# A change to a kernel

A Trainium2 kernel in Tile. Each change is traced through the code before it is run; then its result is given, and at the end why.

## The inputs

From the reference program:

~~~python
D_MODEL = 1024
BATCH = 1
SEQ = 256
DEPTH = 2
D_CONV_A = 512
CONV_A_WIDTH = 3
D_CONV_B = 512
CONV_B_WIDTH = 31
N_HEADS = 16
HEAD_DIM = 64
D_ATTN = N_HEADS * HEAD_DIM
BLOCK_Q = 128
N_GROUPS = 4
EXPERTS_PER_GROUP = 8
N_EXPERTS = N_GROUPS * EXPERTS_PER_GROUP
TOP_K = 2
D_EXPERT = 512
ROW_CHUNK = 256
LN_EPS = 1e-5
DEEPNORM_ALPHA = (2 * DEPTH) ** 0.25
DEEPNORM_BETA = (8 * DEPTH) ** -0.25
N_EVEN = (DEPTH + 1) // 2
N_ODD = DEPTH // 2
D_IN_EVEN = 3 * D_CONV_A + 2 * D_CONV_B
D_MIX_EVEN = D_CONV_A + D_CONV_B
N_HEADS_2 = D_MODEL // HEAD_DIM
MOBA_HEADS = N_HEADS_2 // 2
DIL_HEADS = N_HEADS_2 - MOBA_HEADS
MOBA_BLOCK = 256
MOBA_TOPK = 3
MOBA_QCHUNK = 16
DIL_PAIRS = ((128, 1), (512, 4), (2048, 16))
DIL_BLOCK = 128
NSA_HEADS = N_HEADS_2
NSA_GROUPS = 4
NSA_HPG = NSA_HEADS // NSA_GROUPS
NSA_CMP_LEN = 32
NSA_CMP_STRIDE = 16
NSA_CMP_HIDDEN = 2 * HEAD_DIM
NSA_SEL_BLOCK = 64
NSA_SEL_TOPN = 16
NSA_WINDOW = 512
NSA_WIN_BLOCK = 128
NSA_QCHUNK = 32
def setup_inputs(seed=0):
    out = dict(first_inputs(seed))
    for name, value in second_inputs(seed + 1).items():
        if name != "x":
            out[name + "_2"] = value
    return out
def setup_inputs(seed=0):
    import zlib
    import numpy as np
    out = dict(_drawn_inputs(seed))
    spreads = {}
    factors = {'even_conv_b_bias': 4.733,
     'even_norm_b_b': 8.0,
     'router_group_b': 8.0,
     'router_expert_b': 7.54,
     'norm_mix_2': 8.0,
     'norm_ffn_2': 5.122,
     'norm_ple_2': 200.0,
     'qn_moba_2': 8.0,
     'kn_moba_2': 8.0,
     'qn_dil_2': 8.0,
     'kn_dil_2': 8.0,
     'qn_nsa_2': 8.0,
     'kn_cmp_2': 88.179,
     'kn_slc_2': 8.0,
     'kn_win_2': 8.0,
     'cmp_k_pos_2': 8.0,
     'cmp_k_b1_2': 64.0,
     'cmp_k_b2_2': 170.788,
     'cmp_v_pos_2': 23.47,
     'cmp_v_b1_2': 200.0,
     'cmp_v_b2_2': 64.0}
    for name, (base, spread) in spreads.items():
        noise = np.random.default_rng([zlib.crc32(name.encode()), seed]).standard_normal(out[name].shape)
        drawn = base * np.exp(spread * noise) if base else spread * noise
        out[name] = jnp.asarray(drawn.astype(out[name].dtype))
    for name, factor in factors.items():
        out[name] = (out[name] * factor).astype(out[name].dtype)
    return out
~~~

## The kernel

This version passes the check below. Parts that the changes do not touch are left out, as marked.

~~~python
import heapq
from collections import deque
from contextlib import ExitStack
import numpy as np
import concourse.bass as bass
import concourse.tile as tile
from concourse import mybir
from concourse._compat import with_exitstack
F32 = mybir.dt.float32
F32R = mybir.dt.float32r
BF = mybir.dt.bfloat16
I32 = mybir.dt.int32
AF = mybir.ActivationFunctionType
OP = mybir.AluOpType
AX = mybir.AxisListType
PSUM = bass.MemoryType.PSUM
DRAM = bass.MemoryType.DRAM
SEQ = 256
# ... lines 19 to 52 left out
def tile_kernel(ctx: ExitStack, tc: tile.TileContext, A, out, first=0, last=9):
    nc = tc.nc
    V, S, G, T, Q = nc.vector, nc.scalar, nc.gpsimd, nc.tensor, nc.sync
    NA, NB, NC, ND = 7, 6, 4, 3
    const = ctx.enter_context(tc.tile_pool(name="const", bufs=1))
    sm = ctx.enter_context(tc.tile_pool(name="sm", bufs=2))
# ... lines 59 to 63 left out
    def bank():
        return psum.tile([128, 512], F32, name="ps", tag="ps")
# ... lines 66 to 186 left out
    for i, sh, cut in halves:
# ... lines 188 to 264 left out
    def vector_loads(vr):
        lo, hi = (0 if first < 4 else 8), (14 if last > 3 else 8)
# ... lines 267 to 282 left out
        G.affine_select(trib, ones_t, [[1, 128]], OP.is_gt, 0.0, base=0, channel_multiplier=-1)
# ... lines 284 to 288 left out
        G.iota(iot, [[1, 32]], base=1, channel_multiplier=0, allow_small_or_imprecise_dtypes=True)
    jdent = None
    if last > 3:
        qgain = const.tile([128, 8], F32, name="qgain")
# ... lines 293 to 326 left out
        ps = bank()
        for _ in range(n if first < 4 else 0):
            T.matmul(ps, onesb, onesb[:, None, :].to_broadcast([128, 4, 128]), start=True, stop=True)
    def mm3(ps, lh, ll, rh, rl, start, stop, **kw):
        T.matmul(ps, lh, rh, start=start, stop=False, **kw)
        T.matmul(ps, lh, rl, start=False, stop=False, **kw)
        T.matmul(ps, ll, rh, start=False, stop=stop, **kw)
    def feat_unit(xh, xl, opening=False):
        ps = bank()
# ... lines 336 to 349 left out
        ps = bank()[:, 0:256]
# ... lines 351 to 355 left out
        ps = bank()
# ... lines 357 to 371 left out
        V.tensor_scalar(t, src, scale, eps, op0=OP.mult, op1=OP.add)
        r = sm.tile([128, n], F32, name=name + "r")
        G.tensor_tensor(out=r, in0=t, in1=expo[:, :n], op=OP.pow)
# ... lines 375 to 384 left out
    class Rows:
        def __init__(self, c):
            self.c = c
            self.st = sm.tile([128, 2, 6], F32, name="lnst")
            self.src = [x[:, c, n * 512:(n + 1) * 512] for n in range(2)]
        def add(self, n, ps):
# ... lines 391 to 412 left out
        ps = bank()
# ... lines 414 to 444 left out
    def conv_mix():
        mp = rt["pool"]
        with tc.tile_pool(name="cm", bufs=1, reuse_waits="tile") as cp:
# ... lines 448 to 525 left out
            for i in range(2):
                pc = feat_unit(xh, xl)
                sc = cp.tile([128, 2, SEQ], F32, name="sc", tag="sg")
# ... lines 529 to 699 left out
    def moe(layer):
        stage = 2 * layer + 1
        with tc.tile_pool(name="wd", bufs=ND, reuse_waits="tile") as wd, \
                tc.tile_pool(name="mg", bufs=2, reuse_waits="tile") as mg:
# ... lines 704 to 737 left out
            def weigh(g):
# ... lines 739 to 745 left out
                S.activation(dwt.rearrange("p a b -> p (a b)"), ps, AF.Copy)
# ... lines 747 to 768 left out
            def down(e):
# ... lines 770 to 782 left out
                for c in range(4):
                    S.activation(y4s[q][32 * ee:32 * ee + 32, c * 256:(c + 1) * 256], pd[32 * c:32 * c + 32, 0:256],
                                 AF.Copy)
# ... lines 786 to 801 left out
            def row_norm(t, n):
                q = slice(n * 512, (n + 1) * 512)
                for j, op in ((0, OP.mult), (1, OP.add)):
                    ps = bank()
                    T.matmul(ps, ident[0:2, j:j + 1].to_broadcast([2, 128]), t[0:2, q], start=True, stop=True)
                    for c in range(2):
                        V.tensor_tensor(out=x[:, c, q], in0=x[:, c, q], in1=ps, op=op)
            def overflow():
                pos, wt = rt["pos"], rt["wt"]
                rv = nc.values_load(rt["flag"], min_val=0, max_val=SEQ)
                with tc.If(rv > CAP):
# ... lines 813 to 817 left out
                    xt = [hl.tile([128, 4, SEQ], F32, name="xt", tag="h") for _ in range(2)]
# ... lines 819 to 826 left out
                    with tc.For_i(0, NE, 1) as ei:
# ... lines 828 to 830 left out
                        for j in range(4):
# ... lines 832 to 838 left out
                            for n in range(2):
                                Q.dma_start(wdt, wdv[:, j, n * 512:(n + 1) * 512])
                                for c in range(2):
                                    T.matmul(py, hh[:, c * 128:(c + 1) * 128], wdt, start=True, stop=True)
                                    o = x[:, c, n * 512:(n + 1) * 512]
                                    V.scalar_tensor_tensor(o, py, wcol[:, c, :], o, op0=OP.mult, op1=OP.add)
            gathered(0, 0, rt["first"])
            early = None
            if last > 3 and layer == 0:
                early = block2_consts(*[hl.tile([128, D], F32, name="consts", tag="l") for _ in range(2)])
# ... lines 849 to 886 left out
            dst = [x[:, c, :] for c in range(2)] if last == stage or stage == 1 else \
                [hl.tile([128, D], F32, name="xn", tag="h") for _ in range(2)]
# ... lines 889 to 916 left out
    def stick_mix():
        with tc.tile_pool(name="st", bufs=1, reuse_waits="tile") as cp, \
                tc.tile_pool(name="stw", bufs=2, reuse_waits="tile") as cw:
            xh, xl, yh, yl = take_c()
            identb = cp.tile([128, 128], BF, name="identb")
            G.affine_select(identb, ones_t, [[-1, 128]], OP.is_equal, 0.0, base=0, channel_multiplier=1)
            neg = cw.tile([128, 128], F32, name="neg", tag="kt", bufs=1)
            G.memset(neg, -BIG)
            negb = cp.tile([128, 128], BF, name="negb")
            G.affine_select(negb, neg, [[-1, 128]], OP.is_ge, 0.0, base=0, channel_multiplier=1)
            none = cp.tile([128, 1], F32R, name="none")
            G.memset(neg, -1.0)
            G.tensor_copy(none, neg[:, 0:1])
# ... lines 930 to 937 stand in the diff
                vs = [turned(c, kq) for kq in range(2)]
                warm(5 if c == 0 else 8)
                xf = [cw.tile([128, 4, 128], F32, name="xf", tag=t, bufs=3 if c else 1)
                      for t in (("sp", "sp") if c else ("vt", "kt"))]
                for i in range(4):
                    S.activation(xf[0][:, i, :], vs[0][:, i, :], AF.Identity, scale=g(i), bias=b(i))
                    V.tensor_scalar(xf[1][:, i, :], vs[1][:, i, :], g(4 + i), b(4 + i), op0=OP.mult, op1=OP.add)
                for kq in range(2):
                    s = (slice(None), slice(4 * kq, 4 * kq + 4), slice(c * 128, (c + 1) * 128))
                    S.activation(xh[s], xf[kq], AF.Copy)
                    (V if c else G).tensor_tensor(out=xl[s], in0=xf[kq], in1=xh[s].bitcast(F32), op=OP.subtract)
            split_to(here[0] + 3)
            gb = []
            def end_load(name, n):
                gb.append(cp.tile([128, 512], F32, name="gb"))
                Q.dma_start(gb[-1], flat(A[name], n * 512, [[0, 128], [1, 512]]))
            def end_norm(n, op):
                v = x[:, :, n * 512:(n + 1) * 512]
                V.tensor_tensor(out=v, in0=v, in1=gb[-1][:, None, :].to_broadcast([128, 2, 512]), op=op)
            end_load("ln_ffn_g", 0)
            for i, (n, name, op) in enumerate(((0, "ln_ffn_g", OP.mult), (0, "ln_ffn_b", OP.add),
                                               (1, "ln_ffn_g", OP.mult), (1, "ln_ffn_b", OP.add))):
                if i:
                    later(3 * i + 9, lambda name=name, n=n: end_load(name, n))
                later(3 * i + 11, lambda n=n, op=op: end_norm(n, op))
            later(5, rt["prep"])
            def zmm(o, l, r, start=False, stop=False):
                T.matmul(o, l, r, start=start, stop=stop, skip_group_check=True)
# ... lines 966 to 1004 stand in the diff
                    po = bank()
                    for i in range(2):
# ... lines 1007 to 1017 stand in the diff
                for n, f in STICK:
                    for m in range(2):
# ... lines 1020 to 1029 stand in the diff
                ps = tok_unit(xh, xl)
                vt = cw.tile([128, 2, 256], F32, name="vt", bufs=1)
                V.tensor_copy(vt.rearrange("p a b -> p (a b)"), ps)
                attn(hg, qt, kt, vt)
            give_c(3)
            mixer_out(yh, yl, 1)
    xt2 = x.rearrange("p c d -> p (c d)").rearrange("p (k t) -> p k t", k=8)
    class Norm:
        def __init__(self, pool, tag, i, late):
            self.pool, self.g = pool, fv(NORM + i)
            self.squares = {2: (0,), 4: (1, 2, 3)} if late else {u + 1: (u,) for u in range(4)}
            self.h = pool.tile([128, 8, SEQ], F32R, name="xh", tag=tag + "h")
            self.l = pool.tile([128, 8, SEQ], F32R, name="xl", tag=tag + "l")
            self.sum = pool.tile([128, SEQ], F32, name="ssum")
        def put(self, u, alone=False):
            if u < 4:
                for k in (2 * u, 2 * u + 1):
                    if alone and u % 2:
                        V.tensor_scalar(self.h[:, k, :], xt2[:, k, :], self.g(k), None, op0=OP.mult)
                    else:
                        S.activation(self.h[:, k, :], xt2[:, k, :], AF.Copy, scale=self.g(k))
# ... lines 1051 to 1056 left out
            for v in self.squares.get(u, ()):
                sq = self.pool.tile([128, 2, SEQ], F32, name="sq", bufs=2)
                S.activation(sq, xt2[:, 2 * v:2 * v + 2, :], AF.Square)
                if v == 0:
                    G.tensor_tensor(out=self.sum, in0=sq[:, 0, :], in1=sq[:, 1, :], op=OP.add)
                elif v == 3:
                    self.sums = [self.sum, sq[:, 0, :], sq[:, 1, :]]
                else:
                    for m in range(2):
                        G.tensor_tensor(out=self.sum, in0=self.sum, in1=sq[:, m, :], op=OP.add)
# ... lines 1067 to 1075 left out
        def spread(self):
            self.rb = self.pool.tile([128, SEQ], F32, name="rb")
            ps = bank()
            for c in range(2):
                rc = self.pool.tile([128, 128], F32, name="rc", bufs=2)
                V.tensor_copy(rc, self.r[:, c:c + 1].to_broadcast([128, 128]))
                T.transpose(ps[:, c * 128:(c + 1) * 128], rc, ident)
            S.activation(self.rb, ps[:, 0:256], AF.Copy)
    def enter(norm):
        g, b = fv(LN_FFN_G + 1), fv(LN_FFN_B + 1)
        rows_ = rt.get("rows")
        if rows_ is None:
            rows_ = [hl.tile([128, D], F32, name="xn", tag="l") for _ in range(2)]
# ... lines 1089 to 1091 left out
        for c in range(2):
            vs = [turned(c, kq, rows_) for kq in range(2)]
            warm(8)
            for j in range(8):
# ... lines 1096 to 1099 left out
                elif k < 4:
                    S.activation(o, v, AF.Identity, scale=g(k), bias=b(k))
                else:
                    V.tensor_scalar(o, v, g(k), b(k), op0=OP.mult, op1=OP.add)
        for u in range(5):
            norm.put(u, True)
    def leave(u, pool):
        ps = bank()
# ... lines 1108 to 1113 left out
        S.activation(o[:, 0, :], v[:, 0, :], AF.Copy)
# ... lines 1115 to 1117 left out
    def add_unit(u, ps, nxt):
        V.tensor_tensor(out=xt2[:, 2 * u:2 * u + 2, :], in0=xt2[:, 2 * u:2 * u + 2, :],
                        in1=ps.rearrange("p (m t) -> p m t", m=2), op=OP.add)
        nxt(u)
    def feat_out(yh, yl, nxt):
        pss = [bank() for _ in range(4)]
        def part(u, h, l, c0, ks):
            for m in range(2):
                q = slice(c0 + m * 128, c0 + m * 128 + 128)
                for i, k in enumerate(ks):
# ... lines 1128 to 1145 left out
    def head_norm(pool, ps, norm, name):
# ... lines 1147 to 1150 left out
        V.tensor_reduce(out=ss, in_=sq.rearrange("p (c h d) -> p c h d", c=2, h=4), axis=AX.X, op=OP.add)
        V.tensor_tensor(out=ss, in0=ss, in1=norm.rq[:, :, None].to_broadcast([128, 2, 4]), op=OP.mult)
        V.tensor_scalar(ss, ss, RMS_EPS, None, op0=OP.add)
        rr = sm.tile([128, 2, 4], F32, name="hrs")
        G.tensor_tensor(out=rr, in0=ss, in1=expo[:, 0:8].rearrange("p (c h) -> p c h", c=2), op=OP.pow)
        o = pool.tile([128, 2, 256], F32, name=name, tag="tk", bufs=2)
        def scale():
            V.tensor_tensor(out=rr, in0=rr, in1=norm.r[:, :, None].to_broadcast([128, 2, 4]), op=OP.mult)
            for c in range(2):
                V.tensor_tensor(out=o[:, c, :].rearrange("p (h d) -> p h d", h=4), in0=v[:, c],
                                in1=rr[:, c, :, None].to_broadcast([128, 4, 64]), op=OP.mult)
        return o, scale
    def turn_heads(o, perm, swap):
        ps = bank()
        for m in range(2):
            for c in range(2):
# ... lines 1167 to 1175 stand in the diff
            S.activation(o[:, c, :], ps[:, c * 256:(c + 1) * 256], AF.Copy, scale=r[:, c:c + 1])
        return o
    def bias_load(dst, which, h0, n):
        for hf in range(2):
            S.dma_start(dst[:, :, hf * 128:(hf + 1) * 128],
                        flat(lines, (which * 16 + h0) * 512 + (1 - hf) * 128, [[1, 128], [512, n], [1, 128]]))
    PARTS = ((256, 128), (0, 256))
    class Pair:
        def __init__(self, pool, scores, starts, biases, gate, values):
            self.pool, self.scores, self.starts, self.biases = pool, scores, starts, biases
            self.gate, self.values = gate, values
        def a(self):
# ... lines 1188 to 1191 left out
            for r in range(2):
                for c, (a, n) in enumerate(PARTS):
                    V.tensor_tensor_reduce(out=s[:, r, a:a + n], in0=banks[r][:, self.starts[c]:self.starts[c] + n],
                                           in1=self.biases[r][:, 0:n], scale=1.0, scalar=3e38, op0=OP.add,
                                           op1=OP.min, accum_out=m[:, r, c:c + 1])
            for r in range(2):
                for c, (a, n) in enumerate(PARTS):
                    S.activation(s[:, r, a:a + n], s[:, r, a:a + n], AF.Exp, scale=-1.0, bias=m[:, r, c:c + 1],
                                 accum_out=l[:, r, c:c + 1])
        def b(self):
            l, s = self.l, self.s
            V.reciprocal(l, l)
            if self.gate is not None:
                V.tensor_tensor(out=l, in0=l, in1=self.gate, op=OP.mult)
            for r in range(2):
                for c, (a, n) in enumerate(PARTS):
                    V.tensor_scalar(s[:, r, a:a + n], s[:, r, a:a + n], l[:, r, c:c + 1], None, op0=OP.mult)
        def c(self):
            o = self.p = self.pool.tile([128, 2, 384], F32, name="pT", bufs=2)
            for r in range(2):
                pt = bank()
                for i, a in enumerate((256, 128, 0)):
                    T.transpose(pt[:, i * 128:(i + 1) * 128], self.s[:, r, a:a + 128], jdent)
                S.activation(o[:, r, :], pt[:, 0:384], AF.Copy)
        def d(self):
            self.values(self.p)
    def pv(po, vt, fs, p, start, stop, **kw):
        for i in range(2):
            for r in range(2):
                q = slice(64 * r, 64 * r + 64)
                if i == 0:
                    T.matmul(po[q, 0:256], vt[:, 0, fs[r]], p[:, r, 0:256], start=start, stop=False, **kw)
                else:
                    T.matmul(po[q, 128:256], vt[:, 1, fs[r]], p[:, r, 256:384], start=False, stop=stop, **kw)
    def heads_out(yh, yl, k, po):
        S.activation(yh[:, k, :], po[:, 0:256], AF.Copy)
        V.tensor_tensor(out=yl[:, k, :], in0=po[:, 0:256], in1=yh[:, k, :].bitcast(F32), op=OP.subtract)
# ... lines 1229 to 1249 stand in the diff
                        heads_out(yh, yl, 2 * hg + m, po)
                    t = Pair(cw, scores, (256, 0), [bias[:, 2 * m + r, :] for r in range(2)], None, values)
                    n = m + (hg < 3)
                    later(1 + n, t.a)
                    later(2 + n, t.b)
                    later(4 + n, t.c)
                    later(5 + n, t.d)
            later(2, cur.stats)
            if sl:
                later(8, sl["go"])
            def bias_of(hg):
                bias = cw.tile([128, 4, 256], F32, name="bias")
                bias_load(bias, 0, 4 * hg, 4)
                return bias
            bias = bias_of(0)
            for hg in range(4):
                dil = hg // 2
# ... lines 1267 to 1273 stand in the diff
                kt = cw.tile([128, 2, 256], F32, name="kT")
                def turn_k(kn=kn, kt=kt, dil=dil):
                    S.activation(kt, turn_heads(kn, ident, True), AF.Copy, scale=qgain[:, 3 + dil:4 + dil])
                later(2 + (hg < 3), turn_k)
                vt = scaled_values(cw, tok_unit(xh, xl), cur.r, "vt")
                attn(hg, kt, vt, bias)
                if hg < 3:
                    bias = bias_of(hg + 1)
# ... lines 1282 to 1284 left out
    def ffn(cp, cw, i, cur, nxt, extra):
        xh, xl = cur.h, cur.l
        acc = [bank() for _ in range(4)]
        act = {}
        def down(f, after=None):
            ah, al = act.pop(f)
            if after:
                hs = [half(), half(2)]
                for u in range(4):
                    for m in range(2 * u, 2 * u + 2):
                        q = slice(m * 128, (m + 1) * 128)
# ... lines 1296 to 1302 left out
            for k in range(2):
                h, l = half()
                for m in range(8):
                    q = slice(m * 128, (m + 1) * 128)
# ... lines 1307 to 1313 left out
        for f in range(NF):
# ... lines 1315 to 1317 left out
            rbv = cur.rb[:, None, :].to_broadcast([128, 2, SEQ])
            a = cw.tile([128, 2, SEQ], F32, name="act")
# ... lines 1320 to 1325 left out
            ah = cw.tile([128, 2, SEQ], F32R, name="ah")
            al = cw.tile([128, 2, SEQ], F32R, name="al")
            S.activation(ah, a, AF.Copy)
# ... lines 1329 to 1335 left out
    class Ple:
# ... lines 1337 to 1340 left out
        def turn(self):
# ... lines 1342 to 1346 left out
            self.h = self.pool.tile([128, 2, SEQ], F32R, name="ph")
            self.l = self.pool.tile([128, 2, SEQ], F32R, name="pl")
            v = ps.rearrange("p (k t) -> p k t", k=2)
            S.activation(self.h, v, AF.Copy)
            V.tensor_tensor(out=self.l, in0=v, in1=self.h.bitcast(F32), op=OP.subtract)
        def project(self):
            self.pp = self.pool.tile([128, 8, SEQ], F32, name="pp")
            hs = [half(), half(2)]
            for u in range(4):
                ps = bank()
                for m in range(2):
                    q = slice((2 * u + m) * 128, (2 * u + m + 1) * 128)
# ... lines 1359 to 1361 left out
                S.activation(self.pp[:, 2 * u:2 * u + 2, :], ps.rearrange("p (m t) -> p m t", m=2), AF.Copy)
    def ple(cp, cw, pl, cur, nxt):
# ... lines 1364 to 1368 left out
        def gate(k, ps):
            g = gs[k] = cw.tile([128, SEQ], F32, name="act")
            V.tensor_tensor(out=g, in0=cur.rb, in1=ps, op=OP.mult)
            S.activation(g, g, AF.Sigmoid)
        def finish(k):
            g, o = gs.pop(k), xt2[:, k, :]
            V.tensor_tensor(out=g, in0=g, in1=pl.pp[:, k, :], op=OP.mult)
            V.tensor_tensor(out=o, in0=o, in1=g, op=OP.add)
# ... lines 1377 to 1384 left out
            if k:
                finish(k - 1)
            on_pool[0] = k % 2 == 1
            tick()
        on_pool[0] = False
        finish(7)
        nx(4)
    def nsa_mix(bp, sl, cur, nxt):
# ... lines 1393 to 1401 stand in the diff
            cb = cp.tile([128, 2, 16, 16], F32, name="cb")
            kst = cp.tile([128, 4, 272], F32, name="kst")
            kwt = cp.tile([128, 4, 256], F32, name="kwt")
            vc = cp.tile([128, 4, 64], F32, name="vc")
            gate = cp.tile([128, 2, 16, 3], F32, name="gate")
            pc = [cp.tile([128, 2, 4, 32], F32, name=f"pc{i}") for i in range(2)]
            for i in range(2):
                G.memset(pc[i], 0.0)
            G.memset(cb[:, :, 15, :], BIG)
# ... lines 1411 to 1416 left out
            def pairs(n, t):
                kp = cw.tile([128, 5, 128], F32, name="kp" + n, tag="sS", bufs=3)
                G.memset(kp[:, 4, :], 0.0)
                v = turn_heads(t, ident, False).rearrange("p m (t b) -> p b m t", b=2)
                for q in range(2):
                    S.activation(kp[0:64, q:4:2, :], v[64 * q:64 * q + 64, 0], AF.Copy)
# ... lines 1423 to 1427 left out
            def hidden(n):
# ... lines 1429 to 1434 left out
                V.tensor_tensor(out=b1[n], in0=b1[n], in1=ps[:, 60:61], op=OP.add)
                hid[n] = cp.tile([128, 4, 32], F32, name="hid" + n)
                G.memset(hid[n], 0.0)
                S.activation(hid[n][:, :, 0:15], ps[:, 0:60].rearrange("p (g c) -> p g c", g=4),
                             AF.Gelu_apprx_tanh, bias=b1[n])
            def cmp_k():
# ... lines 1441 to 1443 left out
                V.tensor_tensor(out=kc, in0=ps[:, 0:64], in1=b2["k"], op=OP.add)
# ... lines 1445 to 1449 left out
                V.tensor_scalar(kcd, kc[:, None, :].to_broadcast([128, 2, 64]), rr, None, op0=OP.mult)
                kept["kcd"] = kcd
            def cmp_k2():
                ps = bank()
                T.transpose(ps[:, 0:128], kept["kcd"].rearrange("p a d -> p (a d)"), ident)
                V.tensor_scalar(kst[:, :, 256:272], ps[:, 0:128].rearrange("p (g c) -> p g c", g=4)[:, :, 0:16],
                                qgain[:, 5:6], None, op0=OP.mult)
            def cmp_v0():
                kept["hd4"] = cw.tile([128, 4, 4, 32], F32, name="hd4", tag="pT", bufs=2)
                V.tensor_copy(kept["hd4"], hid["v"][:, :, None, :].to_broadcast([128, 4, 4, 32]))
            def cmp_v():
# ... lines 1461 to 1465 left out
                V.tensor_tensor(out=vc, in0=ps[:, 0:256].rearrange("p (g d) -> p g d", g=4),
                                in1=b2["v"][:, None, :].to_broadcast([128, 4, 64]), op=OP.add)
            def bias_of(g):
                bias = cw.tile([128, 4, 256], F32, name="bias")
# ... lines 1470 to 1472 left out
            for n in ("k", "v"):
                t = scaled_values(cw, tok_unit(xh, xl), cur.r, "ct", tag="tk")
# ... lines 1475 to 1480 left out
            for j, dst in enumerate((kst, kwt)):
                kn, ks = head_norm(cw, tok_unit(xh, xl), cur, "kn")
                later(1, ks)
                def turn_k(j=j, dst=dst, kn=kn):
                    ps = turn_heads(kn, ident, True)
                    for q in range(2):
                        gn = qgain[64 * q:64 * q + 64, 6 + j:7 + j]
                        S.activation(dst[0:64, q:4:2, 0:256], ps[64 * q:64 * q + 64], AF.Copy, scale=gn)
# ... lines 1489 to 1493 left out
            def gates():
# ... lines 1495 to 1497 left out
                for c in range(2):
                    S.activation(rc[:, c, :], ps[:, c * 48:(c + 1) * 48], AF.Sigmoid, scale=cur.r[:, c:c + 1])
            def gates2():
                ps = bank()
                T.matmul(ps[:, 0:96], jdent, rc.rearrange("p c n -> p (c n)"), start=True, stop=True)
                V.tensor_copy(gate.rearrange("p c h b -> p (c h b)"), ps[:, 0:96])
            def gate_unit():
# ... lines 1505 to 1508 left out
                S.activation(gt[64:112], ps[64:112, 0:256].rearrange("p (c t) -> p c t", c=2), AF.Copy)
                tick()
                later(1, gates)
                later(2, gates2)
            steps = []
            def step():
                i = step.n
                step.n += 1
                for j, f in ((i, "a"), (i - 1, "b"), (i - 2, "c"), (i - 3, "d")):
                    if 0 <= j < len(steps):
# ... lines 1519 to 1550 stand in the diff
                def values(p, m, b):
                    if b == "s":
                        st["po", m] = bank()
                    po = st["po", m]
                    pv(po, vals[b == "w"], [f, f], p, b == "s", False)
                    if (m, b) == (1, "s"):
                        cmp2()
                    if b == "w":
                        for r in range(2):
                            hh = 2 * m + r
                            T.matmul(po[64 * r:64 * r + 64, 0:256], vc[32 * hh:32 * hh + 32, g, :],
                                     st["pct"][32 * hh:32 * hh + 32, :], start=False, stop=True)
                        heads_out(yh, yl, 2 * g + m, po)
                def cmp1():
                    scm = st["scm"]
# ... lines 1566 to 1568 left out
                    V.tensor_tensor(out=scm, in0=scm, in1=mn[:, :, :, None].to_broadcast([128, 4, 2, 16]),
                                    op=OP.subtract)
                    S.activation(scm, scm, AF.Exp, scale=-1.0)
                    st["cmp"] = True
                def cmp1b():
                    scm = st["scm"]
                    l = sm.tile([128, 4, 2], F32, name="cl")
                    V.tensor_reduce(out=l, in_=scm, axis=AX.X, op=OP.add)
# ... lines 1577 to 1582 left out
                    for i in range(2):
                        V.tensor_tensor(out=pcg[:, 1 - i, :, 0:16], in0=scm[:, :, i, :],
                                        in1=l[:, :, i, None].to_broadcast([128, 4, 16]), op=OP.mult)
                def cmp2():
                    ps = bank()
                    for c in range(2):
                        T.transpose(ps[:, c * 128:(c + 1) * 128], pc[g % 2][:, c].rearrange("p h c -> p (h c)"), jdent)
                    pct = cw.tile([128, 256], F32, name="pct", bufs=1)
                    S.activation(pct, ps[:, 0:256], AF.Copy)
                    st["pct"] = pct
                for m, b in ((0, "s"), (1, "s"), (0, "w"), (1, "w")):
                    def scores(m=m, b=b):
                        if (m, b) == (1, "w"):
                            cmp1b()
                        return slc(m) if b == "s" else win(m)
                    steps.append(Pair(cw, scores, (272, 0) if b == "s" else (256, 0),
                                      [bias[:, 2 * m + r, :] for r in range(2)], gate_of(m, 1 if b == "s" else 2),
# ... lines 1600 to 1606 stand in the diff
                qs, turn_q = q_unit(g)
                later(2, qs)
                later(3, turn_q)
            for j in range(2):
                vals.append(scaled_values(cp, tok_unit(xh, xl), cur.r, f"val{j}"))
                later(1, step)
            on_pool[0] = True
            for g in (2, 3):
                qs, turn_q = q_unit(g)
# ... lines 1616 to 1618 left out
                qs()
# ... lines 1620 to 1631 left out
    def small_loads(pool):
        sl = {n: {} for n in ("pos", "w2", "b1", "b2")}
        todo = []
        for n in ("k", "v"):
            for key, shape, src in (("pos", [16, 128], A[f"cmp_{n}_pos_2"][0].rearrange("(l b) d -> l (b d)", b=2)),
# ... lines 1637 to 1639 left out
                sl[key][n] = pool.tile(shape, F32, name="c" + key + n)
                todo.append((sl[key][n], src))
# ... lines 1642 to 1644 left out
        sl["go"] = go
        return sl
    def second_block():
        nonlocal jdent, sm
        with tc.tile_pool(name="b2", bufs=1, reuse_waits="tile") as bp, tc.tile_pool(name="sm2", bufs=2) as sm:
            jdent = bp.tile([128, 128], F32, name="jdent")
            G.affine_select(jdent, ones_t, [[1, 128]], OP.is_equal, 0.0, base=-127, channel_multiplier=1)
# ... lines 1652 to 1666 left out
            if first > 3:
                with tc.tile_pool(name="b2c", bufs=1) as cp:
# ... lines 1669 to 1673 left out
            sl = small_loads(bp) if last >= 7 else None
            if s0 > 4 and sl:
                sl["go"]()
            if s0 == 4:
                cur = ab_mix(bp, cur, nxt(4), sl)
            for i, base in ((0, 5), (1, 8)):
                if base == 8 and s0 <= 7 <= last:
                    cur = nsa_mix(bp, sl, cur, nxt(7))
                if s0 <= base + 1 and last >= base:
                    with tc.tile_pool(name="ff", bufs=1, reuse_waits="tile") as cp, \
                            tc.tile_pool(name="ffw", bufs=2, reuse_waits="tile") as cw:
                        pl = Ple(cp, i) if last > base else None
                        if s0 <= base:
                            on_pool[0] = False
                            cur = ffn(cp, cw, i, cur, nxt(base), [(12, pl.turn)] if pl else [])
                        else:
                            pl.turn()
                        if pl:
                            cur2 = []
                            def nx1():
                                cur2.append(nxt(base + 1)())
                                return cur2[0].put
                            ple(cp, cw, pl, cur, nx1)
# ... lines 1697 to 1727 left out
def kernel(**inputs):
# ... lines 1729 to 1738 left out
    for i, (shape, dtype) in enumerate(_OUTS):
        outs.append(nc.dram_tensor(f"out_{i}_dram", shape, mybir.dt.from_np(np.dtype(dtype)),
# ... lines 1741 to 1745 left out
~~~

## The check

Each version is built for the chip and then run in the instruction-level simulator with its race detector on. The run must end, and the outputs must be finite and agree with the reference within bounds. A version can fail by a data race, a semaphore race, a deadlock, NaN or inf, wrong values, a read of memory that it has not written, or a refusal by the build. The simulator fills memory that was never written with NaN and refuses most reads of bytes that still belong to an earlier tile. Tile gives a tile its slot at its first write; tiles of one tag take their slots in the order in which the code first writes them, while other ready work may be reordered; a deadlock over slots is found when the kernel is built.

## Change 1, to the kernel above

~~~diff
--- before.py
+++ after.py
@@ -930,8 +930,6 @@
             nones = none.to_broadcast([128, 128])
             ntri = cp.tile([128, 128], F32R, name="ntri")
             G.affine_select(ntri, neg, [[-1, 128]], OP.is_ge, 0.0, base=0, channel_multiplier=1)
-            qz = cp.tile([128, 2, 2, SEQ], F32, name="qz")
-            G.memset(qz, 0.0)
             g, b = fv(LN_FFN_G + 0), fv(LN_FFN_B + 0)
             warm(6)
             for c in range(2):
@@ -966,39 +964,39 @@
             def attn(hg, qt, kt, vt):
                 st = {}
                 def scores(m):
-                    z0, z1 = bank(), bank()
-                    z0v = z0.rearrange("p (r t) -> p r t", r=2)
-                    z1v = z1[:, 0:256].rearrange("p (r t) -> p r t", r=2)
-                    zmm(z0v, kt[:, m, 0:128], qt[:, m], start=True)
-                    zmm(z0v[:, :, 0:128], identb, negb[:, None, :].to_broadcast([128, 2, 128]))
-                    zmm(z1v, kt[:, m, 128:256], qt[:, m, :, 128:256], start=True)
-                    zmm(z1v, identb, negb[:, None, :].to_broadcast([128, 2, 128]))
-                    sp = cw.tile([128, 768], F32, name="sp", bufs=3)
-                    for z, a, n in ((z0, 0, 512), (z1, 512, 256)):
-                        S.activation(sp[:, a:a + n], z[:, 0:n], AF.Abs)
+                    zs = [bank()[:, 0:384] for _ in range(2)]
+                    for lo in (0, 128):
+                        for r in range(2):
+                            q = slice(64 * r, 64 * r + 64)
+                            zmm(zs[r][:, 256:384] if lo else zs[r][:, 0:256], kt[q, m, lo:lo + 128], qt[q, m, lo:],
+                                start=not lo)
+                    for z in zs:
+                        zmm(z.rearrange("p (a t) -> p a t", a=3)[:, 0:3:2], identb,
+                            negb[:, None, :].to_broadcast([128, 2, 128]))
+                    sp = cw.tile([128, 2, 384], F32, name="sp", bufs=3)
+                    for r in range(2):
+                        S.activation(sp[:, r], zs[r], AF.Abs)
                     S.activation(sp, sp, AF.Exp, scale=-1.0)
                     S.activation(sp, sp, AF.Ln, bias=ones_t[:, 0:1])
-                    for z, a, n in ((z0, 0, 512), (z1, 512, 256)):
-                        V.scalar_tensor_tensor(sp[:, a:a + n], z[:, 0:n], 0.0, sp[:, a:a + n], op0=OP.max, op1=OP.add)
-                    st[m] = (z0, z1, sp)
+                    for r in range(2):
+                        V.scalar_tensor_tensor(sp[:, r], zs[r], 0.0, sp[:, r], op0=OP.max, op1=OP.add)
+                    st[m] = (zs, sp)
                 def parts(m):
-                    sp = st[m][2]
-                    sh = cw.tile([128, 768], F32R, name="sh")
+                    zs, sp = st[m]
+                    sh = cw.tile([128, 2, 384], F32R, name="sh")
                     S.activation(sh, sp, AF.Copy)
-                    sl = cw.tile([128, 768], F32R, name="sl", tag="sp", bufs=3)
+                    sl = cw.tile([128, 2, 384], F32R, name="sl", tag="sp", bufs=3)
                     V.tensor_tensor(out=sl, in0=sp, in1=sh.bitcast(F32), op=OP.subtract)
-                    st[m] = st[m][:2] + (sh, sl)
+                    st[m] = (zs, sh, sl)
                 def sums(m):
-                    z0, z1, sh, sl = st[m]
-                    z0v = z0.rearrange("p (r t) -> p r t", r=2)
-                    for v in (sh, sl):
-                        zmm(z0, ntri, v[:, 0:512])
-                        zmm(z0v[:, :, 128:256], nones, v[:, 512:768].rearrange("p (r t) -> p r t", r=2),
-                            stop=v is not sh)
-                        zmm(z1[:, 0:256], ntri, v[:, 512:768], stop=v is not sh)
-                    a = cw.tile([128, 768], F32, name="a", tag="sp", bufs=3)
-                    S.activation(a[:, 0:512], z0, AF.Exp)
-                    S.activation(a[:, 512:768], z1[:, 0:256], AF.Exp)
+                    zs, sh, sl = st[m]
+                    for r in range(2):
+                        for v in (sh, sl):
+                            zmm(zs[r][:, 128:256], nones, v[:, r, 256:384])
+                            zmm(zs[r], ntri, v[:, r], stop=v is not sh)
+                    a = cw.tile([128, 2, 384], F32, name="a", tag="sp", bufs=3)
+                    for r in range(2):
+                        S.activation(a[:, r], zs[r], AF.Exp)
                     st[m] = a
                 def values(m):
                     a = st[m]
@@ -1007,11 +1005,11 @@
                         for r in range(2):
                             f = slice(m * 128 + r * 64, m * 128 + r * 64 + 64)
                             if i == 0:
-                                T.matmul(po[64 * r:64 * r + 64, 0:256], vt[:, 0, f], a[:, r * 256:(r + 1) * 256],
+                                T.matmul(po[64 * r:64 * r + 64, 0:256], vt[:, 0, f], a[:, r, 0:256],
                                          start=True, stop=False)
                             else:
-                                T.matmul(po[64 * r:64 * r + 64, 128:256], vt[:, 1, f],
-                                         a[:, 512 + r * 128:640 + r * 128], start=False, stop=True)
+                                T.matmul(po[64 * r:64 * r + 64, 128:256], vt[:, 1, f], a[:, r, 256:384],
+                                         start=False, stop=True)
                     k = 2 * hg + m
                     S.activation(yh[:, k, :], po[:, 0:256], AF.Copy)
                     V.tensor_tensor(out=yl[:, k, :], in0=po[:, 0:256], in1=yh[:, k, :].bitcast(F32), op=OP.subtract)
@@ -1020,10 +1018,9 @@
                         later(n + m - (hg == 3), lambda f=f, m=m: dict(s=scores, p=parts, t=sums, v=values)[f](m))
             for hg in range(4):
                 ps = feat_unit(xh, xl, not hg)
-                qt = qz
-                v = ps.rearrange("p (m t) -> p m t", m=2)
-                S.activation(qt[0:64, :, 0, :], v[0:64], AF.Copy, scale=0.125)
-                V.tensor_scalar(qt[64:128, :, 1, :], v[64:128], 0.125, None, op0=OP.mult)
+                qt = cp.tile([128, 2, SEQ], F32, name="qt")
+                S.activation(qt[:, 0, :], ps[:, 0:256], AF.Copy, scale=0.125)
+                V.tensor_scalar(qt[:, 1, :], ps[:, 256:512], 0.125, None, op0=OP.mult)
                 ps = feat_unit(xh, xl)
                 kt = cw.tile([128, 2, SEQ], F32, name="kt", bufs=1)
                 V.tensor_copy(kt.rearrange("p a b -> p (a b)"), ps)
@@ -1167,9 +1164,17 @@
                 a = m * 256 + (1 - c if swap else c) * 128
                 T.transpose(ps[:, a:a + 128], o[:, c, m * 128:(m + 1) * 128], perm)
         return ps.rearrange("p (m t) -> p m t", m=2)
-    def put_q(qz, ps, gcol):
-        S.activation(qz[0:64, :, 0, :], ps[0:64], AF.Copy, scale=qgain[0:64, gcol:gcol + 1])
-        V.tensor_scalar(qz[64:128, :, 1, :], ps[64:128], qgain[64:128, gcol:gcol + 1], None, op0=OP.mult)
+    def put_q(qt, ps, gcol):
+        S.activation(qt[:, 0, :], ps[:, 0], AF.Copy, scale=qgain[:, gcol:gcol + 1])
+        V.tensor_scalar(qt[:, 1, :], ps[:, 1], qgain[:, gcol:gcol + 1], None, op0=OP.mult)
+    def two_heads(qt, kt, n):
+        bk = [bank(), bank()]
+        for a, lo in ((0, 0), (n, 128)):
+            for r in range(2):
+                q = slice(64 * r, 64 * r + 64)
+                T.matmul(bk[r][:, a:a + n - lo], qt[q, 0:128] if lo else qt[q, 128:256], kt[q, lo:n],
+                         start=True, stop=True)
+        return bk
     def scaled_values(pool, ps, r, name, **kw):
         o = pool.tile([128, 2, 256], F32, name=name, **kw)
         for c in range(2):
@@ -1229,21 +1234,14 @@
     def ab_mix(bp, cur, nxt, sl):
         with tc.tile_pool(name="ab", bufs=1, reuse_waits="tile") as cp, \
                 tc.tile_pool(name="abw", bufs=2, reuse_waits="tile") as cw:
-            qz = cp.tile([128, 2, 2, SEQ], F32, name="qz")
-            G.memset(qz, 0.0)
+            qt = cp.tile([128, 2, SEQ], F32, name="qt")
             yh = bp.tile([128, 8, SEQ], F32R, name="yh", tag="qh")
             yl = bp.tile([128, 8, SEQ], F32R, name="yl", tag="ql")
             xh, xl = cur.h, cur.l
             def attn(hg, kt, vt, bias):
                 for m in range(2):
                     def scores(m=m):
-                        bk = []
-                        for r in range(2):
-                            sc = bank()
-                            T.matmul(sc[:, 0:256], qz[:, m, r, 128:256], kt[:, m, :], start=True, stop=True)
-                            T.matmul(sc[:, 256:384], qz[:, m, r, 0:128], kt[:, m, 128:256], start=True, stop=True)
-                            bk.append(sc)
-                        return bk
+                        return two_heads(qt[:, m, :], kt[:, m, :], 256)
                     def values(p, m=m):
                         po = bank()
                         pv(po, vt, [slice(m * 128 + r * 64, m * 128 + r * 64 + 64) for r in range(2)], p, True, True)
@@ -1267,7 +1265,7 @@
                 qn, qs = head_norm(cw, tok_unit(xh, xl), cur, "qn")
                 later(1, qs)
                 def turn_q(qn=qn, dil=dil):
-                    put_q(qz, turn_heads(qn, jdent, False), dil)
+                    put_q(qt, turn_heads(qn, jdent, False), dil)
                 later(4 if not hg else 3, turn_q)
                 kn, ks = head_norm(cw, tok_unit(xh, xl), cur, "kn")
                 later(1, ks)
@@ -1393,9 +1391,7 @@
         with tc.tile_pool(name="ns", bufs=1, reuse_waits="tile") as cp, \
                 tc.tile_pool(name="nsw", bufs=2, reuse_waits="tile") as cw:
             pos, w2, b1, b2 = [sl[n] for n in ("pos", "w2", "b1", "b2")]
-            qz = [cp.tile([128, 2, 2, SEQ], F32, name=f"qz{i}") for i in range(2)]
-            for i in range(2):
-                G.memset(qz[i], 0.0)
+            qts = [cp.tile([128, 2, SEQ], F32, name=f"qt{i}") for i in range(2)]
             xh, xl = cur.h, cur.l
             yh = bp.tile([128, 8, SEQ], F32R, name="yh", tag="ph")
             yl = bp.tile([128, 8, SEQ], F32R, name="yl", tag="pl")
@@ -1519,32 +1515,23 @@
                         getattr(steps[j], f)()
             step.n = 0
             def plan(g, bias):
-                qt = qz[g % 2]
+                qt = qts[g % 2]
                 f = slice(g * 64, (g + 1) * 64)
                 st = {}
                 def gate_of(m, b):
                     hd = 4 * g + 2 * m
                     return gate[:, :, hd:hd + 2, b].rearrange("p c h -> p h c")
                 def slc(m):
-                    bk = []
+                    bk = two_heads(qt[:, m, :], kst[:, g, :], 272)
                     if not m:
                         st["scm"] = cw.tile([128, 4, 2, 16], F32, name="scm", bufs=1)
-                    for r in range(2):
-                        sc = bank()
-                        T.matmul(sc[:, 0:272], qt[:, m, r, 128:256], kst[:, g, :], start=True, stop=True)
-                        T.matmul(sc[:, 272:416], qt[:, m, r, 0:128], kst[:, g, 128:272], start=True, stop=True)
-                        bk.append(sc)
+                    for r, sc in enumerate(bk):
                         V.tensor_tensor(out=st["scm"][:, 2 * m + r],
                                         in0=sc[:, 224:512].rearrange("p (c t) -> p c t", c=2)[:, :, 32:48],
                                         in1=cb[:, :, :, 4 * g + 2 * m + r], op=OP.add)
                     return bk
                 def win(m):
-                    bk = []
-                    for r in range(2):
-                        sc = bank()
-                        T.matmul(sc[:, 0:256], qt[:, m, r, 128:256], kwt[:, g, :], start=True, stop=True)
-                        T.matmul(sc[:, 256:384], qt[:, m, r, 0:128], kwt[:, g, 128:256], start=True, stop=True)
-                        bk.append(sc)
+                    bk = two_heads(qt[:, m, :], kwt[:, g, :], 256)
                     if m == 0:
                         cmp1()
                     return bk
@@ -1600,7 +1587,7 @@
                                       lambda p, m=m, b=b: values(p, m, b)))
             def q_unit(g):
                 qn, qs = head_norm(cw, tok_unit(xh, xl), cur, "qn")
-                return qs, lambda: put_q(qz[g % 2], turn_heads(qn, jdent, False), 2)
+                return qs, lambda: put_q(qts[g % 2], turn_heads(qn, jdent, False), 2)
             gate_unit()
             for g in range(2):
                 plan(g, bias_of(g))
~~~

### Trace

1. The hunks, in order.
- 930: removes `qz` [128,2,2,256] and its `G.memset` from `stick_mix`.
- 964: `scores`, `parts` and `sums` move to one bank per head `r` (`zs[r]`, 384 columns), the four score matmuls with 64-partition operands. `sp`, `sh`, `sl` and `a` become [128,2,384] under the same tags.
- 1007: `values` reindexes `a`.
- 1020: `qt = cp.tile([128,2,SEQ])` is allocated inside the `hg` loop. ScalarE writes `qt[:,0,:]` and VectorE writes `qt[:,1,:]`, both from one `ps`.
- 1167: `put_q` splits by `m` instead of by partition half. A new `two_heads` takes two banks.
- 1229 and 1267: `ab_mix` uses `qt` without a memset and calls `two_heads(..., 256)`.
- 1393, 1519 and 1600: `nsa_mix` uses `qts[0..1]` without a memset and calls `two_heads` with 272 and 256.

2. Do the removed memsets leave unwritten bytes? In the old code head `r` sat in partitions 64r..64r+63 of slab `r`, and zeros filled the other half so that K=128 worked. The new `qt` has no slab axis. `put_q` writes `qt[:,0,:]` from `ps[:,0]` and `qt[:,1,:]` from `ps[:,1]`, each 128×256, and `turn_heads` fills columns 0:512 of its bank (a = 0, 128, 256, 384). In `stick_mix` the two writes also cover all of `qt`. The writers stand where the writers of `qz` stood, so each read still follows its write. The waits on the GpSimd memsets vanish, and no printed line needs them. `qgain[:, gcol]` was read in two halves over all 128 partitions before, so those bytes are written.

3. Matmul shapes in the new `scores`.
- lo=0: out `zs[r][:,0:256]`, lhsT `kt[q,m,0:128]` [64,128], rhs `qt[q,m,0:]` [64,256], start=True.
- lo=128: out `zs[r][:,256:384]`, lhsT `kt[q,m,128:256]`, rhs `qt[q,m,128:]` [64,128], start=False.
Both operands start at partition 0 (r=0) or 64 (r=1), which matches the row tile position, and the output starts at partition 0. The K=64 contraction equals the old K=128 contraction minus its zero terms.

4. Does lo=128 with start=False add onto stale PSUM? The issue order is (lo0,r0), (lo0,r1), (lo128,r0), (lo128,r1). The Trainium skill, PSUM — Partial Sum Buffer, states that a first matmul clears the written-bits of the whole 2 KiB bank on the quadrants it writes, and that a later matmul without the flag overwrites where the bit is clear. The lo=0 matmul writes M=128, all four quadrants, and sets only columns 0:256. Columns 256:384 are therefore clear, and the lo=128 matmul overwrites them. `zmm` passes `skip_group_check=True`, which turns off the group check for these matmuls. No second start falls in either bank.

5. Row tiles and banks. The same page warns that two TensorE writes from different row tiles into one bank collide. In the four score matmuls, r=0 (rows 0-63) writes only `zs[0]` and r=1 (rows 64-127) writes only `zs[1]`, and two live tiles hold different banks. The mask matmul that follows uses `identb` on all 128 partitions into `zs[0]`, then `zs[1]`. It spans the rows of both earlier writers, so it is not a disjoint row tile of either. The measured collision concerns row tiles of one tiling mode. For a 64-row matmul followed by a full-row matmul into the same bank, the Trainium skill does not say more than that matmuls start and complete in program order. That order places the mask add after the scores. This pair is the residual risk.

6. Mask placement. `rearrange(a=3)[:, 0:3:2]` selects columns 0:128 and 256:384, shape [128,2,128], matching the broadcast `negb`. Those are key block 0 × query block 0 and key block 1 × query block 1, the two diagonal blocks the old code masked through `z0v[:,:,0:128]` and `z1v`. The bits of both ranges were set by step 4, so the mask accumulates. Each run of the strided output is 128 contiguous fp32 values within the bank.

7. `sums`, by hand for one `r`. The old code applied `ntri` to key block 0 (256 query columns) and key block 1 (128 columns), and applied `nones` times the key block 1 terms onto key block 0 at queries 128:256. The new `zmm(zs[r], ntri, v[:, r])` covers 384 columns, which is both blocks. `zmm(zs[r][:,128:256], nones, v[:, r, 256:384])` is the carry term. Per `r` the order is nones·sh, ntri·sh, nones·sl, ntri·sl with stop on the last, which covers all 384 columns. All bits are set, so all four add. Only the summation order differs. N=384 is within 512. The F32R operand slices start at element 384r and 384r+256, both element-aligned.

8. `values`. Old `a[:, r*256:(r+1)*256]` was key block 0 of head r, now `a[:, r, 0:256]`. Old `a[:, 512+r*128:640+r*128]` was key block 1, now `a[:, r, 256:384]`. The mapping is exact. The `Abs` and `Exp` reads cover 0:384, all written, and the tiles stay at 3072 bytes per partition with two banks per `scores`.

9. The `qt` tag in `stick_mix`. The pool has bufs=1, so hg=1's `qt` needs the slot of hg=0's. A deadlock would need a read of hg=0's `qt` to be written in code after hg=1's first write. The readers are `scores(0)` and `scores(1)`, deferred by `later`, and `STICK` and `later` are left out. The passing code rewrote the single `qz` at this same point, and it was correct, so both `scores` of hg precede the write of hg+1 in code order. The same holds for hg=2→3. The release depends only on earlier matmuls, and no cycle forms. SBUF use shrinks from 4096 to 2048 bytes.

10. Two engines on one PSUM bank. ScalarE reads `ps[:,0:256]` and VectorE reads `ps[:,256:512]`, now on the same quadrants, where the old split was by partition half. On the chip that pair would collide if simultaneous. Both access one Tile tensor, and Tile serializes same-bank accesses of two engines within a tensor, so a wait orders them. `put_q` has the same pair and the same ordering. The writes to `qt[:,0,:]` and `qt[:,1,:]` are disjoint.

11. `two_heads` with n=256.
- a=0: out 0:256, `qt[q,128:256]`, `kt[q,0:256]`.
- a=256, lo=128: out 256:384, `qt[q,0:128]`, `kt[q,128:256]`.
With n=272 the outputs are 0:272 and 272:416 with `kt[q,128:272]`. These match the removed lines. Each matmul has start and stop, and the second start clears bits only, so the data in 0:n stays. Each row tile keeps its own bank. The `scm` read takes columns 256:272 and 400:416, both written, and `scm` is still first written at m=0.

12. Are the upper partitions of `kst` and `kwt` valid? Head r=1 now reads `kst[64:128,g,:]` directly. The printed `turn_k` writes only `dst[0:64,...]`, and the lines after it are left out. The old K=128 matmul put head 1's query on partitions 64:128, so it already needed the keys there, and it passed. `cmp_k2` writes `kst[:,:,256:272]` on all 128 partitions. Both banks are now requested before the `scm` adds, but both were already live until `Pair.a`, so the peak bank count is unchanged.

13. Weighing. No unwritten read, index slip, slot cycle or illegal operand follows from the printed lines. The riskiest new access is the lo=128 matmul with start=False into `zs[r][:,256:384]`, closed by `start=not lo` on the lo=0 matmul of the same bank. Next is the full-row mask matmul after 64-row writes into one bank, which rests on matmul program order and could surface as a bank conflict. The forecast is a pass.

Verdict before the run: it passes the check (chance of passing: 80 in 100).

### Result

The version passed the check. It also gave the right result on a Trainium2 chip.

## Why change 1 passed

A near version failed with a data race:

~~~text
PsumBankConflict: PSUM bank conflict (core 0): PE WRITE(ps_4663) and the earlier PE WRITE(ps_4663) both use PSUM bank 7, partitions 0-31, and nothing orders them: the earlier instruction is PE instruction #2776 and engine PE is only synchronized with PE instructions through #2695. PSUM collision: two Tensor Engine matmuls from different row tiles (stationary operands at SBUF partitions 0 and 64, tiling mode 64x128) write the same PSUM bank quadrant (partitions 0-127 and 0-127) without ordering. The PE array runs different row tiles of one tiling mode concurrently; on trn2 this is NRT error 1004 (PSUM_COLLISION) at 4 or more fp32 columns per matmul and silently wrong sums at 1-2 columns.
[cut]
~~~

From that version to this one (the hunks that bear on the fault; one other is left out):

~~~diff
--- before.py
+++ after.py
@@ -965,39 +965,37 @@
                 st = {}
                 def scores(m):
-                    z0, z1 = bank(), bank()
-                    z0v = z0.rearrange("p (r t) -> p r t", r=2)
-                    z1v = z1[:, 0:256].rearrange("p (r t) -> p r t", r=2)
+                    zs = [bank()[:, 0:384] for _ in range(2)]
+                    for lo in (0, 128):
+                        for r in range(2):
+                            q = slice(64 * r, 64 * r + 64)
+                            zmm(zs[r][:, 256:384] if lo else zs[r][:, 0:256], kt[q, m, lo:lo + 128], qt[q, m, lo:],
+                                start=not lo)
+                    for z in zs:
+                        zmm(z.rearrange("p (a t) -> p a t", a=3)[:, 0:3:2], identb,
+                            negb[:, None, :].to_broadcast([128, 2, 128]))
+                    sp = cw.tile([128, 2, 384], F32, name="sp", bufs=3)
                     for r in range(2):
-                        q, o = slice(64 * r, 64 * r + 64), slice(64 - 64 * r, 128 - 64 * r)
-                        zmm(z0v[:, r], kt[q, m, 0:128], qt[q, m, :], start=not r)
-                        zmm(z1v[:, 1 - r], kt[o, m, 128:256], qt[o, m, 128:256], start=not r)
-                    zmm(z0v[:, :, 0:128], identb, negb[:, None, :].to_broadcast([128, 2, 128]))
-                    zmm(z1v, identb, negb[:, None, :].to_broadcast([128, 2, 128]))
-                    sp = cw.tile([128, 768], F32, name="sp", bufs=3)
-                    for z, a, n in ((z0, 0, 512), (z1, 512, 256)):
-                        S.activation(sp[:, a:a + n], z[:, 0:n], AF.Abs)
+                        S.activation(sp[:, r], zs[r], AF.Abs)
                     S.activation(sp, sp, AF.Exp, scale=-1.0)
                     S.activation(sp, sp, AF.Ln, bias=ones_t[:, 0:1])
-                    for z, a, n in ((z0, 0, 512), (z1, 512, 256)):
-                        V.scalar_tensor_tensor(sp[:, a:a + n], z[:, 0:n], 0.0, sp[:, a:a + n], op0=OP.max, op1=OP.add)
-                    st[m] = (z0, z1, sp)
+                    for r in range(2):
+                        V.scalar_tensor_tensor(sp[:, r], zs[r], 0.0, sp[:, r], op0=OP.max, op1=OP.add)
+                    st[m] = (zs, sp)
                 def parts(m):
-                    sp = st[m][2]
-                    sh = cw.tile([128, 768], F32R, name="sh")
+                    zs, sp = st[m]
+                    sh = cw.tile([128, 2, 384], F32R, name="sh")
                     S.activation(sh, sp, AF.Copy)
-                    sl = cw.tile([128, 768], F32R, name="sl", tag="sp", bufs=3)
+                    sl = cw.tile([128, 2, 384], F32R, name="sl", tag="sp", bufs=3)
                     V.tensor_tensor(out=sl, in0=sp, in1=sh.bitcast(F32), op=OP.subtract)
-                    st[m] = st[m][:2] + (sh, sl)
+                    st[m] = (zs, sh, sl)
                 def sums(m):
-                    z0, z1, sh, sl = st[m]
-                    z0v = z0.rearrange("p (r t) -> p r t", r=2)
-                    for v in (sh, sl):
-                        zmm(z0, ntri, v[:, 0:512])
-                        zmm(z0v[:, :, 128:256], nones, v[:, 512:768].rearrange("p (r t) -> p r t", r=2),
-                            stop=v is not sh)
-                        zmm(z1[:, 0:256], ntri, v[:, 512:768], stop=v is not sh)
-                    a = cw.tile([128, 768], F32, name="a", tag="sp", bufs=3)
-                    S.activation(a[:, 0:512], z0, AF.Exp)
-                    S.activation(a[:, 512:768], z1[:, 0:256], AF.Exp)
+                    zs, sh, sl = st[m]
+                    for r in range(2):
+                        for v in (sh, sl):
+                            zmm(zs[r][:, 128:256], nones, v[:, r, 256:384])
+                            zmm(zs[r], ntri, v[:, r], stop=v is not sh)
+                    a = cw.tile([128, 2, 384], F32, name="a", tag="sp", bufs=3)
+                    for r in range(2):
+                        S.activation(a[:, r], zs[r], AF.Exp)
                     st[m] = a
                 def values(m):
~~~

Without the zero-padded `qz`, the score matmuls contract over 64 partitions: head 0 from partition 0, head 1 from partition 64. These are two row tiles of one tiling mode. The rule comes from the Trainium skill, PSUM — Partial Sum Buffer, and the message agrees: different row tiles of one tiling mode may not write one bank and quadrant without ordering.

The near version kept one bank per key block. `zmm(z0v[:, r], kt[q, m, 0:128], qt[q, m, :], start=not r)` writes `z0` from partition 0, then from 64; `z1v[:, 1 - r]` takes the same pair in reverse. Alternating banks adds no wait. The message names one tile, `ps_4663`, written with operands "at SBUF partitions 0 and 64"; it is likely `z0` or `z1`, and the message does not say which. The passing kernel before the change shared those banks safely because its matmuls spanned all 128 partitions.

The line that keeps this version right is `zs = [bank()[:, 0:384] for _ in range(2)]` with `zs[r]` as output: each row tile owns a bank, 256 + 128 = 384 of 512 columns. `bk = [bank(), bank()]` does the same in `two_heads`. The `start=not lo` matmul clears the bank's bits, so columns 256:384 are overwritten. The chip run gave the right result too.

The trace in hindsight. Step 5 decided it: each row tile writes only its own `zs[r]`, exactly what the near version lacked. The result settles step 5's doubt: the full-row `identb` matmul after 64-row writes into one bank raised no conflict, and the chip result was right. It also settles the start=False write of step 4 and the `qt` slot of step 9. Step 9 rested on the left-out `STICK` and `later`, step 12 on the left-out rest of `turn_k`, and step 2's claim about `qgain` on its left-out writers.

To carry over. When a change replaces a zero-padded 128-partition contraction with 64-partition operands at partitions 0 and 64, list the PSUM tile each matmul writes and check that no bank and quadrant receives both row tiles without ordering. Then recheck which matmul carries `start` in each bank under the new layout.
